# A change to a kernel

A Trainium2 kernel in raw Bass. Each change is traced through the code before it is run; then its result is given, and at the end why.

## The inputs

From the reference program:

~~~python
D_MODEL = 1024
BATCH = 1
SEQ = 256
DEPTH = 1
MEM_LEN = 256
D_MIX = D_MODEL
SSD_DIM = D_MIX // 2
SSD_HEAD_DIM = 64
SSD_HEADS = SSD_DIM // SSD_HEAD_DIM
SSD_GROUPS = 2
SSD_STATE = 64
CONV_K = 4
CHUNK = 128
SB_DIM = D_MIX - SSD_DIM
SB_HEAD_DIM = 64
SB_HEADS = SB_DIM // SB_HEAD_DIM
Q_BLOCK = 128
XA_HEADS = 4
XA_HEAD_DIM = 128
XA_DIM = XA_HEADS * XA_HEAD_DIM
D_FF = 4 * D_MODEL
EPS = 1e-5
GN = SSD_GROUPS * SSD_STATE
CONV_DIM = SSD_DIM + 2 * GN
IN_DIM = SSD_DIM + CONV_DIM + SSD_HEADS + 3 * SB_DIM
DEPTH_2 = 2
N_MIXERS = 2
N_CONV_LAYERS = (DEPTH_2 + N_MIXERS - 1) // N_MIXERS
N_NSA_LAYERS = DEPTH_2 // N_MIXERS
CONV_WIDTH = 31
N_HEADS = 16
HEAD_DIM = 64
N_KV = 4
GROUP = N_HEADS // N_KV
ROT_DIM = HEAD_DIM // 4
ROPE_THETA = 500000.0
CMP_LEN = 32
CMP_STRIDE = 16
CMP_HIDDEN = 256
SEL_LEN = 64
SEL_TOPK = 16
WINDOW = 512
D_FF_2 = 2816
FFN_CONV_WIDTH = 3
EPS_2 = 1e-6
PROJ_SIZES = (N_HEADS * HEAD_DIM,) + (N_KV * HEAD_DIM,) * 6 + (3 * N_HEADS,)
def setup_inputs(seed=0):
    out = dict(first_inputs(seed))
    for name, value in second_inputs(seed + 1).items():
        if name != "x":
            out[name + "_2"] = value
    return out
def setup_inputs(seed=0):
    import zlib
    import numpy as np
    out = dict(_drawn_inputs(seed))
    spreads = {}
    factors = {'conv_b': 3.416,
     'ssd_norm_g': 4.237,
     'sb_norm_g': 4.076,
     'norm_xa_g': 8.0,
     'norm_mem_g': 8.0,
     'norm_ff_g': 3.09,
     'conv_b_pw1_2': 3.88,
     'conv_ln_b_2': 4.075,
     'nsa_q_norm_2': 8.0,
     'nsa_kc_norm_2': 8.0,
     'nsa_ks_norm_2': 8.0,
     'nsa_kw_norm_2': 8.0,
     'nsa_pe_k_2': 8.0,
     'ffn_b_dw_2': 4.377}
    for name, (base, spread) in spreads.items():
        noise = np.random.default_rng([zlib.crc32(name.encode()), seed]).standard_normal(out[name].shape)
        drawn = base * np.exp(spread * noise) if base else spread * noise
        out[name] = __import__('jax').numpy.asarray(drawn.astype(out[name].dtype))
    for name, factor in factors.items():
        out[name] = (out[name] * factor).astype(out[name].dtype)
    return out
~~~

## The kernel

This version passes the check below. Parts that the changes do not touch are left out, as marked.

~~~python
from contextlib import ExitStack
import numpy as np
import concourse.bass as bass
from concourse import mybir
P = 128
T = 256
TT = T // P
D = 1024
KD = D // P
CH = 1024
RAW = 6
SPL = 4
AHEAD = 3
SSD_TILES, SSD_HEADS, SB_HEADS = 4, 8, 8
# ... lines 15 to 34 left out
START = {}
_n = 0
for _name, _count in LAYERS:
    START[_name] = _n
# ... lines 39 to 81 left out
Y_BASE = {"mem": 0, "mixer": 8, "xa": 16, "pw2": 20, "nsa": 28}
SUMMED = ["xa", "ff", "ffn2_0", "ffn2_1"]
def program(nc, x_d, mem_d, stream_d, vec_d, const_d, small_d, out_d):
    stack = ExitStack()
    with stack:
        def sb(name, shape, dt=F32, where=stack):
            return where.enter_context(nc.sbuf_tensor(name, shape, dt))
        sems = {}
        def sem(name):
            if name not in sems:
                sems[name] = stack.enter_context(nc.semaphore(name))
            return sems[name]
        X = sb("X", [P, KD, T])
        G = sb("G", [P, KD, T])
        GY = sb("GY", [P, KD, T])
        SQ = sb("SQ", [P, KD, T])
        XH, XL = sb("XH", [P, KD, T], F32R), sb("XL", [P, KD, T], F32R)
        YH, YL = sb("YH", [P, KD, T], F32R), sb("YL", [P, KD, T], F32R)
# ... lines 100 to 105 left out
        RS = sb("RS", [P, T])
        RS2 = sb("RS2", [P, T])
# ... lines 108 to 110 left out
        RST = sb("RST", [P, TT])
        def group(specs):
            inner = ExitStack()
            got = {n: sb(n, s, dt, inner) for n, s, dt in specs}
# ... lines 115 to 121 stand in the diff
                   ("EAL", [P, 8], F32), ("ABC", [P, TT, 8, P], F32), ("MM0", [P, 8, P], F32),
                   ("BT", [P, P], F32),
                   ("CBM", [P, 4, P], F32), ("ACL", [P, 3, 8], F32), ("DS", [P, 8], F32), ("DSX", [P, 12], F32)])
        XP, CV, XB, ZT, QT, KT, V, MEM = (A[n] for n in ("XP", "CV", "XB", "ZT", "QT", "KT", "V", "MEM"))
        MK, MV, DTR, DT, DTE, AN, EAL = (A[n] for n in ("MK", "MV", "DTR", "DT", "DTE", "AN", "EAL"))
        ABC, BT = (A[n] for n in ("ABC", "BT"))
        CE = SQ[:, 4:6, :].rearrange("p k (h l) -> p (k h) l", h=2)
        MM = (A["MM0"], ABC[:, 1])
        SEG = (CV[:, 0:4, :].rearrange("p k (h l) -> p (k h) l", h=2),
               XP.rearrange("p k t -> p (k t)")[:, 0:1024].rearrange("p (h l) -> p h l", h=8))
        EA = ABC[:, 0]
        XC = MEM[:, 4:8, :].rearrange("p k t -> p (k t)").rearrange("p (a n) -> p a n", a=2)
        XCD = CV[:, 4:6, :].rearrange("p k t -> p (k t)")
# ... lines 135 to 142 stand in the diff
                   ("DG", [P, KD, 4 * QUADS, 32], F32)])
        SG, AT, UPAD, CX, MU, CD, STK, DG = (B[n] for n in ("SG", "AT", "UP", "CX", "MU", "CD", "STK", "DG"))
        C = group([("GU", [P, 2, T], F32), ("UH", [P, 2, T], F32R), ("UL", [P, 2, T], F32R),
# ... lines 146 to 148 left out
        E = group([("HS", [P, 6, 2, T], F32),
                   ("QN", [P, 8, T], F32), ("QP", [P, 8, T], F32), ("KN", [P, 2, T], F32), ("KR", [P, 4, T], F32),
                   ("KCV", [P, 4, T], F32), ("CBUF", [P, 2, 4, T], F32),
                   ("NV", [P, TT, 512], F32), ("GT", [P, TT, 48], F32), ("RSN", [P, TT], F32),
# ... lines 153 to 158 left out
        acc = stack.enter_context(nc.psum_tensor("acc", [P, 2, 512], F32))
        big = stack.enter_context(nc.psum_tensor("big", [P, 4, 512], F32))
        mis = stack.enter_context(nc.psum_tensor("mis", [P, 2, 512], F32))
        raw_loaded = [sem(f"raw_loaded{i}") for i in range(RAW)]
        w_high, w_low, w_used = sem("w_high"), sem("w_low"), sem("w_used")
        acc_free = sem("acc_free")
        x_ready, xh_ready, xl_ready = sem("x_ready"), sem("xh_ready"), sem("xl_ready")
        gy_ready, yh_ready, yl_ready = sem("gy_ready"), sem("yh_ready"), sem("yl_ready")
        sq_ready, nps_ready, rstd_ready = sem("sq_ready"), sem("nps_ready"), sem("rstd_ready")
        dve_chain, act_chain, pool_chain = sem("dve_chain"), sem("act_chain"), sem("pool_chain")
        def vec(name, i=0):
            return VEC[:, VCOL[name] + i:VCOL[name] + i + 1]
# ... lines 171 to 180 left out
        TILE = {}
# ... lines 182 to 192 left out
        class Chain:
            def __init__(self, eng, sem_):
                self.eng, self.sem, self.base, self.k, self.turn, self.per = eng, sem_, 0, 0, None, 0
            def add(self, ins):
# ... lines 197 to 202 left out
            def link(self, ins):
                self.eng.wait_ge(self.sem, self.add(ins))
# ... lines 205 to 216 left out
            def to(self, n):
                while self.issued < min(n, last_chunk):
                    self.one(0, 0, self.issued)
                    self.issued += 1
# ... lines 221 to 227 left out
        def YS(p):
            return ZT[:, p]
# ... lines 230 to 270 left out
        def pe_nsa(pe, tile, token_part, three, rstd_columns, chunk_ready, acc_ready):
# ... lines 272 to 296 left out
            def compress():
                for kv in range(2):
# ... lines 299 to 301 left out
                    for i in range(4):
# ... lines 303 to 311 left out
                        ins.then_inc(w_used, 1)
# ... lines 313 to 361 left out
            def scores(i):
                j, br = i // 2, i % 2
                k = KR[:, 2 * br + j // 4, :]
                if i >= 2:
                    pe.wait_ge(sem("at_exp"), i - 1)
                for q, o, n in ((slice(P, T), 0, T), (slice(0, P), T, P)):
                    for e in range(2):
                        h = slice(64 * e, 64 * e + 64)
                        pe.matmul(big[:, 2 * br + e, o:o + n], QP[h, j, q], k[h, 0:n], start=o == 0, stop=True,
                                  skip_group_check=True)
                for e in range(2):
                    ins = pe.matmul(big[:, 2 * br + e, P:P + T].rearrange("p (c n) -> p c n", c=2), IDR[:, :], NCR[:, :, :],
                                    start=False, stop=True, skip_group_check=True)
                ins.then_inc(sem("at_s"), 1)
# ... lines 376 to 384 left out
            def outputs(i):
                j, br = i // 2, i % 2
                o = acc[:, j % 2, 0:T]
                if br == 0:
                    q = slice(32 * (j % 4), 32 * (j % 4) + 32)
                    if j == 0:
                        pe.wait_ge(sem("pct_done"), 1)
                    if j >= 2:
                        pe.wait_ge(yl_ready, Y_BASE["nsa"] + j - 1)
                    pe.matmul(o, VB[q, j // 4, :], PCT[q, j // 4, :], start=True, stop=False, skip_group_check=True)
                pe.wait_ge(sem("at_pt"), i + 1)
                for m in range(2):
                    for e in range(2):
                        v = 128 * (2 * (j // 4) + e) + 64 * br
                        ins = pe.matmul(o[64 * e:64 * e + 64, m * P:T], NV[:, m, v:v + 64],
                                        PT[:, i % 2, e, m * T:m * P + T], start=False, stop=br == 1 and m == 1,
                                        skip_group_check=True)
                ins.then_inc(sem("at_o"), 1)
# ... lines 403 to 501 left out
        def dve_nsa(dve, ch, sp, used, scaled, rstd_done):
# ... lines 503 to 630 left out
            for i in range(STEPS + 5):
# ... lines 632 to 650 left out
                if 3 <= i <= STEPS + 2:
# ... lines 652 to 654 left out
                    dve.tensor_copy(PT[:, (i - 3) % 2], mis[:, :, 0:384]).then_inc(sem("at_pt"), 1)
                if i >= 6 and i % 2 == 0:
                    j = (i - 6) // 2
                    dve.wait_ge(yh_ready, Y_BASE["nsa"] + j + 1)
                    dve.tensor_tensor(YL[:, j], acc[:, j % 2, 0:T], YH[:, j].bitcast(F32), ALU.subtract).then_inc(yl_ready, 1)
        def pool_nsa(pool):
            for x in (KB[:, :, :], HREP[:, :, :, :], PC[:, :, :]):
                pool.memset(x, 0.0).then_inc(sem("nsa_zeros"), 1)
            for n in range(4, NORMED):
                pool.wait_ge(sem("hrot_read"), n + 1)
                pool.tensor_tensor(QP[:, n - 4], T1[:, n % 2], T2[:, n % 2], ALU.add).then_inc(sem("hp_done"), 1)
            for i in range(STEPS):
# ... lines 667 to 672 left out
                for c, n, tt in ((0, 2, 1), (2, 1, 0)):
                    pool.tensor_tensor(g[:, :, c:c + n], inverse[:, :, tt:tt + 1].broadcast_to([P, 2, n]),
                                       gate[:, :, tt:tt + 1].broadcast_to([P, 2, n]), ALU.mult).then_inc(sem("at_rg"), 1)
# ... lines 676 to 709 left out
        def _(pe):
            def chunk_ready(c):
                pe.wait_ge(w_low, c + 1)
            def acc_ready(t):
                pe.wait_ge(acc_free, t - 1)
            def three(out, slot, cols, hi, lo, start, stop, n=P):
                wh, wl = WH[:, slot, cols:cols + n], WL[:, slot, cols:cols + n]
                pe.matmul(out, wh, hi, start=start, stop=False, skip_group_check=True)
                pe.matmul(out, wh, lo, start=False, stop=False, skip_group_check=True)
                return pe.matmul(out, wl, hi, start=False, stop=stop, skip_group_check=True)
            def sum_square(name, k):
                n = SQ_COUNT.get(name, 8)
                pe.wait_ge(sq_ready, SQ_BASE[name] + k + 1)
# ... lines 723 to 726 left out
            def sum_squares(name):
                for k in range(SQ_COUNT.get(name, 8)):
                    sum_square(name, k)
# ... lines 730 to 739 left out
            def tile(c, t, hi, lo, base=None, slot=None, bank=None, first=False, norm=None):
                slot = c % SPL if slot is None else slot
                bank = t % 2 if bank is None else bank
                chunk_ready(c)
                if not first:
                    acc_ready(t)
                for k in range(KD):
                    if base is not None:
                        pe.wait_ge(base[0], base[1] + k + 1)
                    ins = three(acc[:, bank, 0:T], slot, k * P, hi[:, k], lo[:, k], k == 0, k == KD - 1)
                    if k == KD - 1:
                        ins.then_inc(w_used, 1)
                    if norm is not None:
                        sum_square(norm, k)
            def token_part(c0, t0, hi, lo, i, halves=range(2)):
                if i == 0 and 0 in halves:
                    acc_ready(t0)
                    acc_ready(t0 + 1)
                c = c0 + i
                if 0 in halves:
                    chunk_ready(c)
                for k in halves:
                    kk = 2 * i + k
                    wh, wl = (w[:, c % SPL, k * 512:k * 512 + 512] for w in (WH, WL))
                    for tt in range(TT):
                        o = acc[:, (t0 + tt) % 2, :]
                        xh, xl = (x[:, kk, tt * P:tt * P + P] for x in (hi, lo))
                        pe.matmul(o, xh, wh, start=kk == 0, stop=False, skip_group_check=True)
                        pe.matmul(o, xh, wl, start=False, stop=False, skip_group_check=True)
                        ins = pe.matmul(o, xl, wh, start=False, stop=kk == KD - 1, skip_group_check=True)
                if 1 in halves:
                    ins.then_inc(w_used, 1)
# ... lines 772 to 814 left out
            pe.transpose(big[:, 3, 256:384], XB[:, 4, 0:P], con("ident")).then_inc(sem("bt_ps"), 1)
# ... lines 816 to 825 left out
            for c in range(TT):
# ... lines 827 to 832 left out
            for g in range(2):
                ins = pe.matmul(mis[64 * g:64 * g + 64, 0, 0:256], BT[:, 64 * g:64 * g + 64],
# ... lines 835 to 851 stand in the diff
                return pe.matmul(big[half, 2 + p // 2, (p % 2) * T + c * P:(p % 2) * T + c * P + P],
                                 XC[:, c, 64 * h:64 * h + 64], MM[c][:, h, :], start=c == 0 and h % 4 < 2, stop=c == 0,
                                 skip_group_check=True)
            def carried(h):
                p, gs = h // 2, slice(64 * (h // 4), 64 * (h // 4) + 64)
                half = slice(64 * (h % 2), 64 * (h % 2) + 64)
                return pe.matmul(big[half, 2 + p // 2, (p % 2) * T + P:(p % 2) * T + T],
                                 ST[gs, (h % 4) * 64:(h % 4) * 64 + 64], CE[gs, h % 4, :], start=False, stop=True,
                                 skip_group_check=True)
            pe.wait_ge(sem("mm_done"), 1)
            for h in range(8):
# ... lines 863 to 869 stand in the diff
                          skip_group_check=True).then_inc(sem("sb_c"), 1)
            token_part(START["mem_v"], TILE["mem_v"], YH, YL, 0)
            later(0)
            pe.wait_ge(sem("mm_done"), 2)
            for h in range(8):
                within(1, h)
            pe.wait_ge(sem("ce_done"), 1)
# ... lines 877 to 907 stand in the diff
                    pe.wait_ge(sem("xa_p"), h - 1)
                for tt in range(TT):
                    ins = pe.matmul(big[:, h % 2, tt * T:tt * T + T], QT[:, h, tt * P:tt * P + P], MK[:, h, :],
                                    start=True, stop=True, skip_group_check=True)
                ins.then_inc(sem("xa_s"), 1)
            def xa_turn(h):
# ... lines 914 to 916 left out
                for m in range(2):
                    for tt in range(TT):
# ... lines 919 to 921 left out
            def xa_out(h):
                pe.wait_ge(sem("xa_pt"), h + 1)
                if h >= 2:
                    pe.wait_ge(yl_ready, Y_BASE["xa"] + h - 1)
# ... lines 926 to 940 left out
            for i in range(4):
                c = START["xo"] + i
                chunk_ready(c)
                for m in range(2):
                    t = TILE["xo"] + 2 * i + m
                    acc_ready(t)
                    for k in range(4):
                        if i == 0 and m == 0:
                            pe.wait_ge(yl_ready, Y_BASE["xa"] + k + 1)
                        ins = three(acc[:, t % 2, 0:T], c % SPL, (4 * m + k) * P, YH[:, k], YL[:, k], k == 0, k == 3)
                    ins.then_inc(sem("xo_half") if m == 0 else w_used, 1)
            def wide(c, slot, us, first, last):
# ... lines 953 to 958 left out
                ins.then_inc(w_used, 1)
# ... lines 960 to 1038 left out
            pe.wait_ge(yl_ready, Y_BASE["nsa"] + KD - 1)
# ... lines 1040 to 1043 left out
        def _(act):
            ch = Chain(act, act_chain)
            link = ch.link
            def high(turn, per, cs):
                act.wait_ge(raw_loaded[cs % RAW], plus(turn, 16 * per // RAW, 16 * (cs // RAW + 1)))
                if cs >= SPL:
                    act.wait_ge(w_used, plus(turn, per, cs - SPL + 1))
                act.activation(WH[:, cs % SPL], WR[:, cs % RAW], ACT.Copy).then_inc(w_high, 1)
            sp = Splitter(high)
            def prep_one(name, k):
# ... lines 1054 to 1058 left out
                act.activation(SQ[:, k], X[:, k], ACT.Square).then_inc(sq_ready, 1)
# ... lines 1060 to 1062 left out
            def rstd(name, out):
                act.wait_ge(nps_ready, NORM[name] + 1)
                e = EPS[:, int(NORM[name] > NORM["final"]):int(NORM[name] > NORM["final"]) + 1]
                link(act.activation(LNV[:, :], mis[:, 0, 0:T], ACT.Ln, bias=e, scale=1.0 / NORM_DIM.get(name, D)))
                act.activation(out[:, :], LNV[:, :], ACT.Exp, scale=-0.5).then_inc(rstd_ready, 1)
            def y_high(stage, k):
                act.wait_ge(gy_ready, GY_BASE[stage] + k + 1)
                act.activation(YH[:, k], GY[:, k], ACT.Copy).then_inc(yh_ready, 1)
# ... lines 1071 to 1080 left out
            for k in range(KD):
                act.activation(SQ[:, k], MEM[:, k], ACT.Square).then_inc(sq_ready, 1)
            sp.to(4 + AHEAD)
            rstd("mem", RS2)
            for j in range(6):
                act.wait_ge(sem("cv_done"), j + 1)
                act.activation(XB[:, j], CV[:, j], ACT.Silu).then_inc(sem("xb_done"), 1)
# ... lines 1088 to 1092 left out
            act.wait_ge(acc_free, TILE["z"] + 4)
            act.activation(ZT[:, :, :], ZT[:, :, :], ACT.Silu).then_inc(sem("z_silu"), 1)
# ... lines 1095 to 1100 left out
            act.wait_ge(sem("ds_in"), 1)
            act.activation(DS[:, :], DS[:, :], ACT.Exp).then_inc(sem("ds_done"), 1)
            act.wait_ge(sem("seg_ps"), 2)
# ... lines 1104 to 1117 stand in the diff
                act.activation(SEG[c], SEG[c], ACT.Exp).then_inc(sem("seg_exp"), 1)
                if c == 1:
# ... lines 1120 to 1139 stand in the diff
            rstd("sb", RS2)
            for k in range(4, 8):
                y_high("mixer", k)
            for j in range(KD):
                sp.to(START["w_out"] + j + 1 + AHEAD)
                prep_one("xa", j)
            sp.to(START["xq"] + 1 + AHEAD)
            rstd("xa", RS)
            def xa_exp(h):
                act.wait_ge(sem("xa_nm"), h + 1)
                for tt in range(TT):
# ... lines 1151 to 1153 left out
                act.sem_inc(sem("xa_p"), 1)
            for i in range(XA_HEADS + 3):
# ... lines 1156 to 1164 left out
                if i >= 3:
                    h = i - 3
                    act.wait_ge(sem("xa_o"), h + 1)
                    act.activation(YH[:, h], XO(h), ACT.Copy).then_inc(yh_ready, 1)
# ... lines 1169 to 1194 left out
            for k in range(KD):
                if k % 2 == 0:
                    act.wait_ge(sem("x_res"), k // 2 + 1)
                act.activation(SQ[:, k], X[:, k], ACT.Square).then_inc(sq_ready, 1)
# ... lines 1199 to 1211 left out
            for j in range(8):
                sp.to(C0 + 2 * j + 1 + AHEAD)
                act.wait_ge(acc_free, TILE["pw1"] + 2 * j + 1)
                act.activation(SG[:, j % 2], SG[:, j % 2], ACT.Sigmoid,
                               bias=vec("b_pw1", 2 * j)).then_inc(sem("gate_done"), 1)
# ... lines 1217 to 1219 left out
            for k in range(KD):
                act.wait_ge(sem("cx_centred"), k + 1)
                act.activation(SQ[:, k], CX[:, k], ACT.Square).then_inc(sq_ready, 1)
            rstd("ln", RS2)
            for k in range(KD):
                act.wait_ge(gy_ready, GY_BASE["pw2"] + k + 1)
                silu = ch.add(act.activation(GY[:, k], GY[:, k], ACT.Silu, bias=vec("ln_b", k), scale=vec("ln_g", k)))
                if k >= 1:
                    act.wait_ge(act_chain, silu - 1)
                    act.activation(YH[:, k - 1], GY[:, k - 1], ACT.Copy).then_inc(yh_ready, 1)
            act.wait_ge(act_chain, silu)
            act.activation(YH[:, KD - 1], GY[:, KD - 1], ACT.Copy).then_inc(yh_ready, 1)
# ... lines 1232 to 1270 left out
        def _(dve):
            ch = Chain(dve, dve_chain)
            link = ch.link
            def low(turn, per, cs):
                dve.wait_ge(w_high, plus(turn, per, cs + 1))
                dve.tensor_tensor(WL[:, cs % SPL], WR[:, cs % RAW], WH[:, cs % SPL].bitcast(F32),
                                  ALU.subtract).then_inc(w_low, 1)
            sp = Splitter(low)
            def x_low(name, k, done=None):
                dve.wait_ge(xh_ready, 8 * PREP[name] + k + 1)
                if done is not None:
                    dve.sem_inc(done, 1)
                dve.scalar_tensor_tensor(XL[:, k], X[:, k], gain(name, k), XH[:, k].bitcast(F32), ALU.mult,
                                         ALU.subtract).then_inc(xl_ready, 1)
            def used(c, turn=0, per=0):
                dve.wait_ge(w_used, plus(turn, per, c + 1))
            def scaled(out, ts, turn=0, per=0, wait=True):
                dve.tensor_tensor(out, acc[:, ts % 2, 0:T], RS[:, :], ALU.mult).then_inc(acc_free, 1)
                if wait:
                    dve.wait_ge(acc_free, plus(turn, per, ts + 1))
            def add_square(name, k, before=[0]):
                if k == 0:
                    return
                dve.wait_ge(sq_ready, SQ_BASE[name] + k + 1)
# ... lines 1295 to 1297 left out
                if k < KD - 1:
                    before[0] = ch.add(ins)
                else:
                    ins.then_inc(sem("ssum_ready"), 1)
            def residual(ts, k, name):
                dve.tensor_tensor(X[:, k], acc[:, ts % 2, 0:T], X[:, k], ALU.add).then_inc(x_ready, 1)
            def after_residual(k, name):
                if k > 0:
                    add_square(name, k - 1)
                x_low(name, k, done=acc_free)
                if k == KD - 1:
                    add_square(name, k)
# ... lines 1310 to 1317 stand in the diff
                x_low("mix", k)
            sp.to(2)
            rstd_done("mix")
            def conv_in(j):
                x = lambda i: XP[:, j, i:i + T]
                w = lambda i: vec("conv_w", 4 * j + i)
                link(dve.tensor_scalar(CV[:, j], x(0), w(0), vec("conv_b", j), ALU.mult, ALU.add))
                for i in range(1, 4):
                    ins = dve.scalar_tensor_tensor(CV[:, j], x(i), w(i), CV[:, j], ALU.mult, ALU.add)
# ... lines 1327 to 1329 left out
            for j in range(6):
                sp.to(j + 1 + AHEAD)
                used(START["xbc"] + j)
                scaled(XP[:, j, 3:3 + T], TILE["xbc"] + j)
                conv_in(j)
            for j in range(4):
                used(START["q"] + j)
                t = TILE["q"] + j
                dve.scalar_tensor_tensor(QT[:, j], acc[:, t % 2, 0:T], 0.125, RS[:, :], ALU.mult,
                                         ALU.mult).then_inc(acc_free, 1)
                sp.to(START["q"] + j + 1 + AHEAD)
            rstd_done("mem")
            dve.wait_ge(sem("mem_loaded"), 16)
# ... lines 1343 to 1352 stand in the diff
            dve.wait_ge(sem("rst_ps"), 1)
            link(dve.tensor_copy(RST[:, :], mis[:, 1, 16:18]))
            for j in range(4):
                used(START["z"] + j)
                scaled(ZT[:, j], TILE["z"] + j, wait=False)
# ... lines 1358 to 1360 left out
            used(START["v"] + 3)
            for tt in range(TT):
                dve.tensor_scalar(V[:, tt], acc[:, (TILE["v"] + tt) % 2, :], RST[:, tt:tt + 1], None,
                                  ALU.mult).then_inc(acc_free, 1)
# ... lines 1365 to 1376 left out
            dve.sem_inc(sem("an_done"), 1)
# ... lines 1378 to 1380 left out
            def mem_key(j, ahead=True):
# ... lines 1382 to 1384 left out
                dve.tensor_copy(MK[:, j], acc[:, (TILE["mem_k"] + j) % 2, 0:T]).then_inc(acc_free, 1)
# ... lines 1386 to 1400 left out
            dve.tensor_tensor(DS[:, :], ACL[:, 2, :], ACL[:, 0, :], ALU.subtract).then_inc(sem("ds_in"), 1)
# ... lines 1402 to 1406 left out
            for c in range(TT):
                dve.wait_ge(sem("seg_ps"), c + 1)
                if c == 1:
                    dve.wait_ge(sem("ea_done"), 1)
                for h in range(8):
# ... lines 1412 to 1423 stand in the diff
                mem_key(2 + c, ahead=c == 0)
                if c == 1:
                    softplus(0)
# ... lines 1427 to 1431 left out
            for g in range(2):
                gs = slice(64 * g, 64 * g + 64)
                link(dve.tensor_tensor(CE[gs, :, :], XB[gs, 5, P:T].unsqueeze(1).broadcast_to([64, 4, P]),
                                       EA[gs, 4 * g:4 * g + 4, :], ALU.mult))
            dve.wait_ge(sem("st_ps"), 1)
# ... lines 1437 to 1488 stand in the diff
                after_residual(j, "xa")
                sp.to(START["w_out"] + j + 1 + AHEAD)
            for i in range(XA_HEADS + 3):
                if 2 <= i <= XA_HEADS + 1:
# ... lines 1493 to 1495 left out
                    dve.tensor_tensor(SEG_P(h), SEG_P(h), XSTAT[:, 2, h % 2, :].unsqueeze(2).broadcast_to([P, TT, T]),
                                      ALU.mult).then_inc(sem("xa_pn"), 1)
                if i < XA_HEADS:
# ... lines 1499 to 1502 left out
                    dve.scalar_tensor_tensor(QT[:, i], acc[:, (TILE["xq"] + i) % 2, 0:T], float(P) ** -0.5, RS[:, :],
                                             ALU.mult, ALU.mult).then_inc(acc_free, 1)
# ... lines 1505 to 1509 left out
                if i >= 3:
                    h = i - 3
                    dve.wait_ge(yh_ready, Y_BASE["xa"] + h + 1)
                    dve.tensor_tensor(YL[:, h], XO(h), YH[:, h].bitcast(F32),
                                      ALU.subtract).then_inc(yl_ready, 1)
# ... lines 1515 to 1551 left out
            def add_wide(c, layer, ready, count=1, norm=None):
                for b in range(4):
# ... lines 1554 to 1558 left out
                    dve.tensor_tensor(x, big[:, b, :], x, ALU.add).then_inc(ready, count)
# ... lines 1560 to 1580 left out
            def value_half(j):
                sp.to(START["pw1"] + 2 * j + 2 + AHEAD)
                used(START["pw1"] + 2 * j + 1)
                scaled(AT[:, j % 2], TILE["pw1"] + 2 * j + 1, wait=False)
            def gated(j):
                dve.wait_ge(acc_free, TILE["pw1"] + 2 * j + 2)
# ... lines 1587 to 1589 left out
                dve.scalar_tensor_tensor(UPAD[:, j % UPS, CONV_W - 1:CONV_W - 1 + T], AT[:, j % 2], vec("b_pw1", 2 * j + 1), SG[:, j % 2],
                                         ALU.add, ALU.mult).then_inc(sem("up_ready"), 1)
# ... lines 1592 to 1600 left out
            def conv_out(j):
                dve.wait_ge(sem("taps_ps"), j + 1)
                dve.tensor_tensor(CX[:, j], big[:, j % 4, 0:T], CD[:, j % 2], ALU.add).then_inc(sem("cx_whole"), 1)
# ... lines 1604 to 1619 left out
            for k in range(KD):
                dve.tensor_tensor(CX[:, k], CX[:, k], MU[:, :], ALU.subtract).then_inc(sem("cx_centred"), 1)
            rstd_done("ln")
            for k in range(KD):
                dve.tensor_tensor(GY[:, k], CX[:, k], RS2[:, :], ALU.mult).then_inc(gy_ready, 1)
            for j in range(KD):
                used(START["pw2"] + j)
                t = TILE["pw2"] + j
                dve.scalar_tensor_tensor(X[:, j], acc[:, t % 2, 0:T], vec("b_pw2", j), X[:, j], ALU.add,
                                         ALU.add).then_inc(x_ready, 1)
                after_residual(j, "ffn2_0")
                sp.to(START["pw2"] + j + 1 + AHEAD)
            def ffn(i):
                C0, T0 = START[f"ffn{i}"], TILE[f"ffn{i}"]
                base_u, base_s = FF_TILES + i * UP_TILES, i * UP_TILES
                def step(turn, js, ca):
# ... lines 1636 to 1648 left out
                    dve.scalar_tensor_tensor(CA[:, s], APD[:, s, 2:2 + T], w(2), CA[:, s], ALU.mult,
                                             ALU.add).then_inc(sem("fconv_done"), 1)
# ... lines 1651 to 1689 left out
        def _(pool):
# ... lines 1691 to 1695 left out
            def scaled_x(name):
                pool.wait_ge(xl_ready, 8 * PREP[name] + 8)
                for k in range(KD):
                    pool.tensor_scalar(G[:, k], X[:, k], gain(name, k), None, ALU.mult).then_inc(sem("g_ready"), 1)
            def y_low(stage, k):
                pool.wait_ge(yh_ready, Y_BASE[stage] + k + 1)
                pool.tensor_tensor(YL[:, k], GY[:, k], YH[:, k].bitcast(F32), ALU.subtract).then_inc(yl_ready, 1)
            def u_low_part(turn, per, us):
                pool.wait_ge(sem("u_high"), plus(turn, per, us + 1))
                pool.tensor_tensor(UL[:, us % 2], GU[:, us % 2], UH[:, us % 2].bitcast(F32),
                                   ALU.subtract).then_inc(sem("u_low"), 1)
            pool.memset(ONES[:, :], 1.0).then_inc(sem("ones_done"), 1)
            pool.memset(EPS[:, 0:1], EPS1).then_inc(sem("ones_done"), 1)
            pool.memset(EPS[:, 1:2], EPS2).then_inc(sem("ones_done"), 1)
# ... lines 1710 to 1716 stand in the diff
                if 8 <= j < 24:
                    diagonals(j - 8)
# ... lines 1719 to 1738 left out
def _constants():
# ... lines 1740 to 1746 left out
    half = 8
# ... lines 1748 to 1846 left out
~~~

## The check

Each version is built for the chip and then run in the instruction-level simulator with its race detector on. The run must end, and the outputs must be finite and agree with the reference within bounds. A version can fail by a data race, a semaphore race, a deadlock, NaN or inf, wrong values, a read of memory that it has not written, or a refusal by the build. The simulator fills memory that was never written with NaN and refuses most reads of bytes that still belong to an earlier tile.

## Change 1, to the kernel above

~~~diff
--- before.py
+++ after.py
@@ -115,7 +115,7 @@
             inner.close()
             return got
         A = group([("XP", [P, 6, T + 4], F32), ("CV", [P, 6, T], F32), ("XB", [P, 6, T], F32),
-                   ("ZT", [P, 4, T], F32), ("QT", [P, 4, T], F32), ("KT", [P, 2, 4, T], F32),
+                   ("ZT", [P, 4, T], F32), ("QT", [P, 4, T], F32), ("KT", [P, 4, T], F32),
                    ("V", [P, TT, 512], F32), ("MEM", [P, KD, T], F32),
                    ("MK", [P, 4, T], F32), ("MV", [P, TT, 512], F32),
                    ("DTR", [P, TT, 8], F32), ("DT", [P, TT, 8], F32), ("DTE", [P, TT, 8], F32), ("AN", [P, TT, 8], F32),
@@ -135,8 +135,8 @@
         CBM, ACL, DS, DSX = (A[n] for n in ("CBM", "ACL", "DS", "DSX"))
         ST = SQ[:, 7]
         SBE = MEM[:, 0:4, :].rearrange("p k t -> p (k t)").rearrange("p (a n) -> p a n", a=2)
-        SBP = G[:, 4:8, :].rearrange("p k t -> p (k t)").rearrange("p (a n) -> p a n", a=2)
-        SBW = CV[:, 0:4, :].rearrange("p k t -> p (k t)").rearrange("p (a n) -> p a n", a=2)
+        SBP = G[:, 2:8, :].rearrange("p k t -> p (k t)").rearrange("p (a n) -> p a n", a=4)
+        SBW = CV[:, 0:6, :].rearrange("p k t -> p (k t)").rearrange("p (a n) -> p a n", a=4)
         OS = QT
         B = group([("SG", [P, 2, T], F32), ("AT", [P, 2, T], F32), ("UP", [P, UPS, T + CONV_W - 1], F32),
                    ("CX", [P, KD, T], F32), ("MU", [P, T], F32), ("CD", [P, 2, T], F32), ("STK", [P, UPS, 4, STACKED], F32),
@@ -835,17 +835,19 @@
                                 XCD[:, 256 * g:256 * g + 256], start=True, stop=True, skip_group_check=True)
             ins.then_inc(sem("st_ps"), 1)
             mem_key(3)
-            def scores(h):
-                p = h // 2
-                if h >= 2:
-                    pe.wait_ge(sem("sb_arg"), h - 1)
-                z, k = big[:, h % 2, :], KT[:, h % 2, p, :]
-                pe.matmul(z[:, 0:T], k[:, 0:P], QT[:, p, :], start=True, stop=True, skip_group_check=True)
-                pe.matmul(z[:, T:T + P], k[:, P:T], QT[:, p, P:T], start=False, stop=True,
-                          skip_group_check=True).then_inc(sem("sb_z"), 1)
+            def scores(p):
+                if p == 1:
+                    pe.wait_ge(sem("y_read"), 4)
+                if p >= 2:
+                    pe.wait_ge(sem("sb_arg"), 2 * p - 2)
+                for k, q, o, n in ((slice(0, P), slice(0, T), 0, T), (slice(P, T), slice(P, T), T, P)):
+                    for e in range(2):
+                        r = slice(64 * e, 64 * e + 64)
+                        ins = pe.matmul(big[:, (2 * p + e) % 4, o:o + n], KT[r, p, k], QT[r, p, q], start=o == 0, stop=True,
+                                        skip_group_check=True)
+                ins.then_inc(sem("sb_z"), 1)
             pe.wait_ge(sem("seg_done"), 16)
             scores(0)
-            scores(1)
             def within(c, h):
                 p = h // 2
                 half = slice(64 * (h % 2), 64 * (h % 2) + 64)
@@ -863,7 +865,7 @@
                 within(0, h)
             def later(h):
                 pe.wait_ge(sem("sb_sp"), h + 1)
-                z, s = big[:, h % 2, :], SBP[:, h % 2, :]
+                z, s = big[:, h % 4, :], SBP[:, h % 4, :]
                 pe.matmul(z[:, 0:T], con("neg_upto"), s[:, 0:T], start=False, stop=True, skip_group_check=True)
                 pe.matmul(z[:, P:T], con("neg_ones"), s[:, T:T + P], start=False, stop=True, skip_group_check=True)
                 pe.matmul(z[:, T:T + P], con("neg_upto"), s[:, T:T + P], start=False, stop=True,
@@ -877,31 +879,55 @@
             for h in range(8):
                 ins = carried(h)
             ins.then_inc(sem("y_ps"), 1)
-            def outputs(h):
-                half, p = slice(64 * (h % 2), 64 * (h % 2) + 64), h // 2
-                pe.wait_ge(sem("sb_w"), h + 1)
-                if p >= 2:
-                    pe.wait_ge(sem("os_done"), p - 1)
-                o, w = big[half, 2 + p % 2, 0:T], SBW[:, h % 2, :]
-                pe.matmul(o, V[:, 0, 64 * h:64 * h + 64], w[:, 0:T], start=True, stop=False, skip_group_check=True)
-                pe.matmul(o[:, P:T], V[:, 1, 64 * h:64 * h + 64], w[:, T:T + P], start=False, stop=True,
-                          skip_group_check=True).then_inc(sem("sb_o"), 1)
-            for i in range(SB_HEADS + 1):
-                if 1 <= i < SB_HEADS - 1:
-                    scores(i + 1)
-                if 1 <= i < SB_HEADS:
-                    later(i)
-                if i < SB_HEADS - 2:
-                    token_part(START["mem_v"], TILE["mem_v"], YH, YL, i // 2 + 1, halves=[i % 2])
-                if i == 1:
-                    pe.wait_ge(sem("y_read"), 1)
-                if i >= 1:
-                    outputs(i - 1)
-                if i == 3:
-                    sum_squares("ssd")
+            def outputs(p):
+                pe.wait_ge(sem("sb_w"), 2 * p + 2)
+                if p >= 1:
+                    pe.wait_ge(sem("os_done"), p)
+                for m in range(2):
+                    for e in range(2):
+                        h = 2 * p + e
+                        ins = pe.matmul(mis[64 * e:64 * e + 64, 1, m * P:T], V[:, m, 64 * h:64 * h + 64],
+                                        SBW[:, h % 4, m * T:m * P + T], start=m == 0, stop=m == 1, skip_group_check=True)
+                ins.then_inc(sem("sb_o"), 1)
+            def value_half(n):
+                token_part(START["mem_v"], TILE["mem_v"], YH, YL, n // 2, halves=[n % 2])
+            def out_half(ks):
+                for j in range(2):
+                    chunk_ready(START["w_out"] + j)
+                    acc_ready(TILE["w_out"] + j)
+                for k in ks:
+                    pe.wait_ge(yl_ready, Y_BASE["mixer"] + k + 1)
+                    for j in range(2):
+                        c, t = START["w_out"] + j, TILE["w_out"] + j
+                        ins = three(acc[:, t % 2, 0:T], c % SPL, k * P, YH[:, k], YL[:, k], k == 0, k == KD - 1)
+                        if k == KD - 1:
+                            ins.then_inc(w_used, 1)
+            later(1)
+            value_half(2)
+            scores(1)
+            value_half(3)
+            scores(2)
+            outputs(0)
+            value_half(4)
+            later(2)
+            sum_squares("ssd")
+            later(3)
+            value_half(5)
+            scores(3)
+            outputs(1)
+            later(4)
+            value_half(6)
+            later(5)
+            value_half(7)
+            outputs(2)
+            later(6)
+            later(7)
+            out_half(range(0, 4))
+            outputs(3)
             sum_squares("sb")
-            for j in range(KD):
-                tile(START["w_out"] + j, TILE["w_out"] + j, YH, YL, base=(yl_ready, Y_BASE["mixer"]) if j == 0 else None)
+            out_half(range(4, KD))
+            for j in range(2, KD):
+                tile(START["w_out"] + j, TILE["w_out"] + j, YH, YL)
             def xa_scores(h):
                 pe.wait_ge(acc_free, TILE["xq"] + h + 1)
                 if h >= 2:
@@ -1104,14 +1130,16 @@
             act.activation(EA[:, :, :], big[:, 2:4, :].rearrange("p a (h l) -> p (a h) l", h=4),
                            ACT.Exp).then_inc(sem("ea_done"), 1)
             def sb_soft(h):
-                act.wait_ge(sem("sb_z"), h + 1)
+                act.wait_ge(sem("sb_z"), h // 2 + 1)
+                if h >= 2:
+                    act.wait_ge(sem("sb_sp"), h - 1)
                 e = SBE[:, h % 2, 0:384]
-                link(act.activation(e, big[:, h % 2, 0:384], ACT.Abs))
+                link(act.activation(e, big[:, h % 4, 0:384], ACT.Abs))
                 link(act.activation(e, e, ACT.Exp, scale=-1.0))
                 act.activation(e, e, ACT.Ln, bias=1.0).then_inc(sem("sb_ln"), 1)
             def sb_exp(h):
                 act.wait_ge(sem("sb_arg"), h + 1)
-                w = SBW[:, h % 2, 0:384]
+                w = SBW[:, h % 4, :]
                 act.activation(w, w, ACT.Exp).then_inc(sem("sb_we"), 1)
             for c in range(TT):
                 act.wait_ge(sem("seg_done"), 8 * c + 8)
@@ -1120,20 +1148,29 @@
                     sb_soft(0)
                     sb_soft(1)
                 sp.to(START["mem_k"] + 3 + c + AHEAD)
-            for i in range(SB_HEADS + 1):
-                sp.to(START["mem_v"] + min(i // 2 + 1, 3) + 1 + AHEAD)
-                if 2 <= i < SB_HEADS:
-                    sb_soft(i)
-                if i >= 1:
-                    sb_exp(i - 1)
-                if i == 1:
-                    for p in range(4):
-                        act.wait_ge(sem("ys_done"), p + 1)
-                        act.activation(SQ[:, p], YS(p), ACT.Square).then_inc(sq_ready, 1)
-                if i == 4:
-                    rstd("ssd", RS2)
+            sb_exp(0)
+            sb_exp(1)
+            sb_soft(2)
+            for p in range(4):
+                act.wait_ge(sem("ys_done"), p + 1)
+                act.activation(SQ[:, p], YS(p), ACT.Square).then_inc(sq_ready, 1)
+            sp.to(START["mem_v"] + 2 + AHEAD)
+            sb_soft(3)
+            sb_soft(4)
+            sb_exp(2)
+            sp.to(START["mem_v"] + 3 + AHEAD)
+            sb_soft(5)
+            sb_exp(3)
+            rstd("ssd", RS2)
+            sb_soft(6)
+            sb_exp(4)
+            sb_soft(7)
+            sb_exp(5)
+            sp.to(START["mem_v"] + 4 + AHEAD)
             for k in range(4):
                 y_high("mixer", k)
+            sb_exp(6)
+            sb_exp(7)
             for p in range(4):
                 act.wait_ge(sem("os_done"), p + 1)
                 act.activation(SQ[:, p], OS[:, p], ACT.Square).then_inc(sq_ready, 1)
@@ -1310,8 +1347,6 @@
             def rstd_done(name):
                 dve.wait_ge(rstd_ready, NORM[name] + 1)
             dve.memset(XP[:, :, 0:3], 0.0)
-            for e in range(2):
-                dve.memset(KT[64 * (1 - e):64 * (1 - e) + 64, e], 0.0)
             dve.wait_ge(sem("vec_loaded"), 16)
             sp.to(1)
             for k in range(KD):
@@ -1343,10 +1378,7 @@
             for j in range(4):
                 sp.to(START["k"] + j + 1 + AHEAD)
                 used(START["k"] + j)
-                for e in range(2):
-                    h = slice(64 * e, 64 * e + 64)
-                    ins = dve.tensor_tensor(KT[h, e, j], acc[h, (TILE["k"] + j) % 2, 0:T], RS[h, :], ALU.mult)
-                ins.then_inc(acc_free, 1)
+                dve.tensor_tensor(KT[:, j], acc[:, (TILE["k"] + j) % 2, 0:T], RS[:, :], ALU.mult).then_inc(acc_free, 1)
                 for k in (2 * j, 2 * j + 1):
                     dve.scalar_tensor_tensor(GY[:, k], MEM[:, k], vec("mem_g", k), RS2[:, :], ALU.mult,
                                              ALU.mult).then_inc(gy_ready, 1)
@@ -1412,12 +1444,14 @@
                     dve.tensor_scalar(SEG[c][:, h, :], big[:, 2 * c + h // 4, (h % 4) * P:(h % 4 + 1) * P],
                                       ACL[:, c, h:h + 1], 0.0, ALU.subtract, ALU.min).then_inc(sem("seg_done"), 1)
             def diagonal(x):
-                return x.rearrange("p (a n) -> p a n", a=2)[:, :, 0:P]
+                return x.rearrange("p (a n) -> p a n", n=P)[:, 0:3:2, :]
             strict = con("strict").unsqueeze(1).broadcast_to([P, 2, P])
             def softplus(h):
                 dve.wait_ge(sem("sb_ln"), h + 1)
-                s = SBP[:, h % 2, :]
-                link(dve.scalar_tensor_tensor(s[:, 0:384], big[:, h % 2, 0:384], 0.0, SBE[:, h % 2, 0:384],
+                if h >= 4:
+                    dve.wait_ge(sem("sb_c"), h - 3)
+                s = SBP[:, h % 4, :]
+                link(dve.scalar_tensor_tensor(s, big[:, h % 4, 0:384], 0.0, SBE[:, h % 2, 0:384],
                                               ALU.max, ALU.add))
                 dve.tensor_tensor(diagonal(s), diagonal(s), strict, ALU.mult).then_inc(sem("sb_sp"), 1)
             for c in range(TT):
@@ -1437,52 +1471,80 @@
             dve.tensor_copy(ST[:, :], mis[:, 0, 0:256]).then_inc(sem("ce_done"), 1)
             def arg(h):
                 dve.wait_ge(sem("sb_c"), h + 1)
-                if h >= 2:
-                    dve.wait_ge(sem("sb_o"), h - 1)
-                dve.tensor_scalar(SBW[:, h % 2, 0:384], big[:, h % 2, 0:384], 0.0, None,
-                                  ALU.min).then_inc(sem("sb_arg"), 1)
+                if h >= 4:
+                    dve.wait_ge(sem("sb_o"), (h - 4) // 2 + 1)
+                dve.tensor_scalar(SBW[:, h % 4, :], big[:, h % 4, 0:384], 0.0, None, ALU.min).then_inc(sem("sb_arg"), 1)
             sp.to(START["mem_k"] + 4 + AHEAD)
             softplus(1)
             dve.wait_ge(sem("y_ps"), 1)
             dve.wait_ge(sem("z_silu"), 1)
             for p in range(4):
-                if p == 2:
+                dve.scalar_tensor_tensor(XP[:, p, 0:T], XB[:, p], vec("d_skip", p),
+                                         big[:, 2 + p // 2, (p % 2) * T:(p % 2) * T + T], ALU.mult,
+                                         ALU.add).then_inc(sem("y_read"), 1)
+                if p == 1:
                     arg(0)
-                link(dve.scalar_tensor_tensor(XP[:, p, 0:T], XB[:, p], vec("d_skip", p),
-                                              big[:, 2 + p // 2, (p % 2) * T:(p % 2) * T + T], ALU.mult, ALU.add))
-                if p == 3:
-                    dve.sem_inc(sem("y_read"), 1)
+            arg(1)
+            def gate_y(p):
+                dve.wait_ge(sem("y_read"), p + 1)
                 dve.tensor_tensor(YS(p), XP[:, p, 0:T], ZT[:, p], ALU.mult).then_inc(sem("ys_done"), 1)
             def out_tile(p):
-                dve.wait_ge(sem("sb_o"), 2 * p + 2)
-                dve.tensor_copy(OS[:, p], big[:, 2 + p % 2, 0:T]).then_inc(sem("os_done"), 1)
+                dve.wait_ge(sem("sb_o"), p + 1)
+                dve.tensor_copy(OS[:, p], mis[:, 1, 0:T]).then_inc(sem("os_done"), 1)
             def weights(h):
                 dve.wait_ge(sem("sb_we"), h + 1)
-                d = diagonal(SBW[:, h % 2, :])
+                d = diagonal(SBW[:, h % 4, :])
                 dve.tensor_tensor(d, d, strict, ALU.mult).then_inc(sem("sb_w"), 1)
-            for i in range(1, SB_HEADS + 1):
-                if i >= 2:
-                    arg(i - 1)
-                if 2 <= i < SB_HEADS:
-                    softplus(i)
-                weights(i - 1)
-                sp.to(START["mem_v"] + min(i // 2 + 1, 3) + 1 + AHEAD)
-                if i == SB_HEADS:
-                    used(START["mem_v"] + 3)
-                    for tt in range(TT):
-                        dve.tensor_copy(MV[:, tt], acc[:, (TILE["mem_v"] + tt) % 2, :]).then_inc(acc_free, 1)
-                if i >= 4 and i % 2 == 0:
-                    out_tile((i - 4) // 2)
-                if i == 5:
-                    rstd_done("ssd")
-                    for k in range(4):
-                        dve.scalar_tensor_tensor(GY[:, k], YS(k), vec("ssd_g", k), RS2[:, :], ALU.mult,
-                                                 ALU.mult).then_inc(gy_ready, 1)
+            gate_y(0)
+            gate_y(1)
+            weights(0)
+            weights(1)
+            sp.to(START["mem_v"] + 2 + AHEAD)
+            gate_y(2)
+            gate_y(3)
+            softplus(2)
+            softplus(3)
+            arg(2)
+            out_tile(0)
+            softplus(4)
+            arg(3)
+            weights(2)
+            sp.to(START["mem_v"] + 3 + AHEAD)
+            softplus(5)
+            weights(3)
+            arg(4)
+            rstd_done("ssd")
+            for k in range(4):
+                if k == 2:
+                    out_tile(1)
+                    softplus(6)
+                dve.scalar_tensor_tensor(GY[:, k], YS(k), vec("ssd_g", k), RS2[:, :], ALU.mult,
+                                         ALU.mult).then_inc(gy_ready, 1)
+            arg(5)
+            weights(4)
+            softplus(7)
+            weights(5)
+            sp.to(START["mem_v"] + 4 + AHEAD)
+            used(START["mem_v"] + 3)
+            for tt in range(TT):
+                dve.tensor_copy(MV[:, tt], acc[:, (TILE["mem_v"] + tt) % 2, :]).then_inc(acc_free, 1)
+            arg(6)
+            out_tile(2)
+            arg(7)
+            weights(6)
+            weights(7)
             out_tile(3)
             rstd_done("sb")
-            for k in range(4):
-                dve.scalar_tensor_tensor(GY[:, 4 + k], OS[:, k], vec("sb_g", k), RS2[:, :], ALU.mult,
+            def sb_low(k):
+                dve.wait_ge(yh_ready, Y_BASE["mixer"] + k + 1)
+                dve.tensor_tensor(YL[:, k], GY[:, k], YH[:, k].bitcast(F32), ALU.subtract).then_inc(yl_ready, 1)
+            for k in range(4, KD):
+                dve.scalar_tensor_tensor(GY[:, k], OS[:, k - 4], vec("sb_g", k - 4), RS2[:, :], ALU.mult,
                                          ALU.mult).then_inc(gy_ready, 1)
+                if k >= 6:
+                    sb_low(k - 2)
+            sb_low(KD - 2)
+            sb_low(KD - 1)
             for j in range(KD):
                 used(START["w_out"] + j)
                 residual(TILE["w_out"] + j, j, "xa")
@@ -1710,7 +1772,7 @@
             for k in range(KD):
                 y_low("mem", k)
             scaled_x("mix")
-            for k in range(8):
+            for k in range(4):
                 y_low("mixer", k)
             for j in range(FF_TILES):
                 u_low_part(0, 0, j)
~~~

### Trace

1. The hunks in order.
- Group A: `KT` shrinks from `[P, 2, 4, T]` to `[P, 4, T]`.
- `SBP` becomes four slots of 384 over `G[:, 2:8]`, and `SBW` four slots over `CV[:, 0:6]`.
- PE `scores(p)`: a pair of heads, `big` banks `(2p+e)%4`, one `sb_z` per pair, waits on `y_read` and `sb_arg`.
- PE `later(h)`: bank and slot `h%4`.
- PE tail: `outputs(p)` goes to `mis` bank 1; hand-ordered sequence with `value_half` and `out_half`.
- ACT: `sb_soft` gets an `sb_sp` wait, `sb_exp` uses slot `h%4`, and the loop is replaced by a list, with the `sp.to` calls moved.
- DVE: zeroing of `KT` removed, `KT` written in one instruction, `diagonal`, `softplus` and `arg` on four slots.
- DVE tail: `y_read` per p, `gate_y` separate, hand-ordered list, `sb_low` for YL 4..7.
- Pool: `y_low("mixer", k)` only for k 0..3.

2. Do the new `KT` and row-tiled scores stay legal without the zeros? `KT[r, p, k]` and `QT[r, p, q]` both start at partition 64e, so only the wanted 64 rows contract. All 128 partitions of `KT[:, j]` are written. The two row tiles e=0 and e=1 write banks 2p%4 and (2p+1)%4, never one bank, which satisfies the row-tile rule of the Trainium skill's PSUM page. `start=o == 0` clears each bank once; the piece at 256:384 finds clear bits and overwrites. This closes.

3. Bank reuse in `big`. p=0 uses banks 0 and 1 after `seg_done` 16. p=1 uses banks 2 and 3 after `y_read` 4, which is all four DVE reads. p=2 waits `sb_arg` 2 (args 0 and 1), p=3 waits `sb_arg` 4. `later(h)` waits `sb_sp` h+1, which follows both ACT's Abs and DVE's read. No open pair remains.

4. Slots of 384. G[:, 2:8] has 1536 columns, and 4 × 384 = 1536. `softplus(4)` waits `sb_c` 1, so `later(0)` has read slot 0. `arg(4)` waits `sb_o` 1, so `outputs(0)` has read slots 0 and 1. Slots 2 and 3 of SBW reach columns from 1024 on, where `XCD` lives; PE's read of it ends at `st_ps`, on which DVE has waited. `diagonal` picks blocks 0 and 2, columns 0:128 and 256:384, the same as before. `SBE[:, h%2]` for h=2 waits `sb_sp` 1. Other users of G[:, 2:4] are in left-out lines and are not guessed at.

5. `outputs(p)`: m=0 covers columns 0:256 with weights 0:256, m=1 covers 128:256 with 256:384. The two e values are column tiles of `mis` bank 1. The next pair waits `os_done` p. This holds.

6. Does `y_high("mixer", 0..3)` overwrite YH still needed by mem_v? `value_half(n)` reads YH[n]. ACT's preceding `sp.to(mem_v+4+AHEAD)` waits `w_used` for chunk mem_v+2, so halves 0..5 are done, covering k 0..3. Ordered.

7. Can pool and DVE increments of `yl_ready` mix? DVE's `sb_low(4)` follows `out_tile(3)`, which waits `sb_o` 4. PE issues `outputs(3)` only after `out_half(range(0, 4))` has waited for count 12, all four pool increments. The order is fixed.

8. Splitter calls: does DVE ever need a chunk that ACT issues later? `high` does `.then_inc(w_high, 1)` per chunk, and `low` does `dve.wait_ge(w_high, plus(turn, per, cs + 1))`. `to(n)` issues all chunks below n. Let M = START["mem_v"]. mem_k uses one chunk per `mem_key(j)`, four in all, and the names run on to mem_v, so START["mem_k"]+4 is M. ACT's last call before the list is `sp.to(START["mem_k"] + 3 + c + AHEAD)` at c=1, n = M+3, so ACT has issued chunks up to M+2 and `w_high` stands at M+3. If other chunks lay between the two layers, ACT would have issued still less relative to M.

9. ACT's following order:
- `sb_exp(0)`, `sb_exp(1)`, `sb_soft(2)`;
- `for p in range(4): act.wait_ge(sem("ys_done"), p + 1)` with the squares;
- `sp.to(START["mem_v"] + 2 + AHEAD)`, n = M+5, issuing chunks M+3 and M+4.

So `w_high` reaches M+4 only after ACT has seen `ys_done` at 4.

10. DVE's order after `arg(1)`:
- `gate_y(0)`, `gate_y(1)`, so `ys_done` = 2;
- `weights(0)`, `weights(1)`, which need `sb_we` 2 and are served by ACT;
- `sp.to(START["mem_v"] + 2 + AHEAD)`, where chunk M+3 waits `w_high` ≥ M+4;
- only then `gate_y(2)`, `gate_y(3)`.

Could DVE already have passed M+3 earlier? Its last call was `sp.to(START["mem_k"] + 4 + AHEAD)`, n = M+3, and no earlier one could pass with ACT's count at M+3.

11. The cycle by values. ACT squares YS(0) and YS(1), then at p=2 waits `ys_done` ≥ 3 with the semaphore at 2. DVE waits `w_high` ≥ M+4 with it at M+3. The only printed increment of `ys_done` is in `gate_y`, behind DVE's wait. The only increment of `w_high` is in `high` on ACT, behind ACT's wait. The removed ACT loop ran `sp.to(... + min(i // 2 + 1, 3) + 1 + AHEAD)` at i=0, the same M+5, before any square; the new list loses that early issue.

12. Can PE relieve it? PE goes through `later(1)`, `value_half(2)`, `scores(1)`, `value_half(3)`, `scores(2)`, `outputs(0)` and `value_half(4)` (chunk M+2 is split), then stops at `later(2)` for `sb_sp` 3, which DVE's `softplus(2)` would give. It increments neither semaphore of the cycle. Pool's mixer work waits on `yh_ready`, further on.

13. Weighing: slot, bank and YH/YL reuse all close, and the unseen users of G[:, 2:4] remain a small doubt. The crossed waits of steps 9 to 11 do not depend on timing and occur in every schedule. Forecast: the run stops with ACT on `ys_done` and DVE on `w_high`.

Verdict before the run: it deadlocks (chance of passing: 4 in 100).

### Result

The version deadlocked.

~~~text
DeadlockException: Deadlock detected!
simulate(): machine quiescent with 64 timeline(s) still parked — deadlock:
  core 0 I-1007: parked on SemWait { wait: SyncWait { sync_type: semaphore, id: 150, ant_name: Some("sb_sp"), wait_mode: sem_ge_imm, wait_value: Some(3), wait_reg: None }, receive_overhead_ns: 29 }
  core 0 I-10391: parked on SemWait { wait: SyncWait { sync_type: semaphore, id: 114, ant_name: Some("yh_ready"), wait_mode: sem_ge_imm, wait_value: Some(9), wait_reg: None }, receive_overhead_ns: 35 }
[cut]
~~~

## Trying a fix

Step 11 found this fault. The printed `sb_sp` 3 is PE in `later(2)`, and `yh_ready` 9 is Pool's first mixer `y_low`; both are downstream. The message is cut before ACT and DVE. ACT's `sp.to(START["mem_v"] + 2 + AHEAD)` must precede its `ys_done` waits.

~~~diff
--- before.py
+++ after.py
@@ -1152,8 +1152,8 @@
             sb_exp(1)
             sb_soft(2)
+            sp.to(START["mem_v"] + 2 + AHEAD)
             for p in range(4):
                 act.wait_ge(sem("ys_done"), p + 1)
                 act.activation(SQ[:, p], YS(p), ACT.Square).then_inc(sq_ready, 1)
-            sp.to(START["mem_v"] + 2 + AHEAD)
             sb_soft(3)
             sb_soft(4)
~~~

The moved call needs `w_used` only up to M+1, which the first `token_part` gives before `y_ps`, so it needs no `ys_done`. DVE then passes its own call and reaches `gate_y(2)`. The later waits, followed through both lists to `out_half`, find their increments, and the later splitter calls are not crossed. The deadlock may have hidden a race, most likely over `G[:, 2:4]`, whose other users are left out; that is a modest risk. Chance of passing: 88 in 100.

The patched version passed the check.

The pass confirms that ACT's late `sp.to` was the fault; the patched version was not run on a chip. The patch cures it and keeps all of the change. It gives up only ACT starting the squares of `YS(0)` and `YS(1)` before its splitter copies of chunks M+3 and M+4. By the code, DVE's `sp.to(START["mem_v"] + 2 + AHEAD)` could be moved below `gate_y(3)` instead. The race feared over `G[:, 2:4]` did not show.

## Why change 1 failed

The rule comes from the code: each engine runs its own stream in order, so an increment on which one engine waits must not stand behind another engine's wait that can be met only, directly or through further engines, by work the first engine does after its own wait. Before the change ACT issued all chunks below M+5 at i=0, before the squares, and DVE finished all four `ys_done` before its `sp.to` loop. A chip would hang too (not run); the debugging page of the Trainium skill lists unsatisfiable waits as a cause of hangs.

The trace in hindsight. The forecast was right, and steps 8 to 11 decided it. Recounted: `START["mem_k"]` + 3 + 1 + 3 is M+3, and the removed loop at i=0 gives M+1+1+3 = M+5. Step 8 rests on the left-out layer order for M = `START["mem_k"]` + 4. Step 4, and the text of the fix after it, put all other users of `G[:, 2:4]` in left-out lines, which is false: Pool's `scaled_x` is printed and writes `G[:, k]` for all eight k, and `scaled_x("mix")` is called before the mixer `y_low`. The reads of those values are left out. The patched version keeps that layout and passed, which settles the doubt in the simulator only.

To carry over. When per-engine loops are unrolled into hand-ordered lists, compare each paired `sp.to` on ACT and DVE with the waits around it. An increment may stand behind a wait, as long as that wait does not need something that the engine waiting for the increment does only afterwards.
